# A change to a kernel

A Trainium2 kernel in raw Bass. Each change is traced through the code before it is run; then its result is given, and at the end why.

## The inputs

From the reference program:

~~~python
D_MODEL = 1024
BATCH = 1
SEQ = 256
DEPTH = 2
MEM_LEN = 256
GROUP_WIDTH = D_MODEL // 2
D_MIX = 3 * GROUP_WIDTH
MOBA_HEAD_DIM = 64
MOBA_HEADS = GROUP_WIDTH // MOBA_HEAD_DIM
MOBA_BLOCK = 256
MOBA_TOPK = 3
MOBA_Q_CHUNK = 16
HGRN_HEAD_DIM = 128
HGRN_HEADS = GROUP_WIDTH // HGRN_HEAD_DIM
HGRN_CHUNK = 64
MEM_HEAD_DIM = 128
MEM_HEADS = GROUP_WIDTH // MEM_HEAD_DIM
ROPE_THETA = 500000.0
ROPE_DIM = MOBA_HEAD_DIM // 4
NORM_EPS = 1e-6
IN_COLS = 3 * GROUP_WIDTH + 3 * GROUP_WIDTH + GROUP_WIDTH + D_MIX
CHUNK = 64
RMS_EPS = 1e-6
DN_HEADS = 4
DN_DK = 128
DN_DV = 128
DN_CONV = 4
DN_QKV = 2 * DN_HEADS * DN_DK + DN_HEADS * DN_DV
DN_VAL = DN_HEADS * DN_DV
RET_HEADS = 4
RET_DK = 128
RET_DV = 128
RET_QK = RET_HEADS * RET_DK
RET_VAL = RET_HEADS * RET_DV
ROPE_BASE = 10000.0
GN_EPS = 1e-5
POOL_WINDOWS = (2, 4, 8, 16)
POOL_GROUPS = 4
POOL_GROUP = 128
POOL_WIDTH = POOL_GROUPS * POOL_GROUP
N_BRANCH = 3
D_FF = -(-8 * D_MODEL // (3 * 256)) * 256
def setup_inputs(seed=0):
    out = dict(first_inputs(seed))
    for name, value in second_inputs(seed + 1).items():
        if name != "x":
            out[name + "_2"] = value
    return out
def setup_inputs(seed=0):
    import zlib
    import numpy as np
    out = dict(_drawn_inputs(seed))
    spreads = {}
    factors = {'moba_q_norm': 8.0,
     'moba_k_norm': 8.0,
     'hgrn_o_norm': 3.495,
     'mem_norm_g': 8.0,
     'mem_q_norm': 8.0,
     'mem_k_norm': 8.0,
     'hgrn_lb_logits': 3.122,
     'dn_out_norm_2': 3.759,
     'ret_out_norm_2': 3.28}
    for name, (base, spread) in spreads.items():
        noise = np.random.default_rng([zlib.crc32(name.encode()), seed]).standard_normal(out[name].shape)
        drawn = base * np.exp(spread * noise) if base else spread * noise
        out[name] = __import__('jax').numpy.asarray(drawn.astype(out[name].dtype))
    for name, factor in factors.items():
        out[name] = (out[name] * factor).astype(out[name].dtype)
    return out
~~~

## The kernel

This version passes the check below. Parts that the changes do not touch are left out, as marked.

~~~python
import numpy as np
import concourse.bass as bass
from concourse import mybir
import collections
from contextlib import ExitStack
P = 128
S = 256
TT = S // P
D = 1024
KD = D // P
DEPTH = 2
G = D // 2
MEM = 256
F32_COLS = 512
NH_A, DH_A = 8, 64
NH = 4
# ... lines 17 to 30 left out
CONST_AT = {}
_at = 0
for _n, _w in CONST_WIDTHS:
    CONST_AT[_n] = (_at, _w)
    _at += _w
CONST_COLS = _at
# ... lines 37 to 44 left out
def shape_constants():
# ... lines 46 to 50 left out
    upper = (i[:, None] <= i[None, :])
# ... lines 52 to 141 left out
SPLIT = SPLIT_A | RING_MIX | {f"B{l}.{g}" for l in range(DEPTH) for g in ["M0", "M1"] + [f"F{j}" for j in range(FF_G)] + ["E0", "E1"]}
# ... lines 143 to 167 left out
def mixer_program(nc, w, out):
    F = mybir.dt.float32
    FR = mybir.dt.float32r
# ... lines 171 to 174 left out
    with ctx:
        def sb(name, shape, dt=F):
            return ctx.enter_context(nc.sbuf_tensor(name, shape, dt))
        def sem(name):
            return ctx.enter_context(nc.semaphore(name))
        wt = sb("wt", [P, SLOTS, UNIT_K, F32_COLS])
        wt_byte = nc.sbuf_base - 4 * SLOTS * UNIT_K * F32_COLS
        ARENA = 38400
        arena = sb("arena", [P, ARENA])
        arena_byte = nc.sbuf_base - 4 * ARENA
        x = sb("x", [P, TT, D])
        hT = sb("hT", [P, TT, KD, P])
        hT_byte = nc.sbuf_base - 4 * TT * KD * P
        const = sb("const", [P, CONST_COLS])
        const_byte = nc.sbuf_base - 4 * CONST_COLS
        assert (const_byte - arena_byte) % (4 * LINE) == 0
        cols = sb("cols", [P, COL_A_ROWS + COL_B_ROWS])
        rot = sb("rot", [P, 2, 4, ROT])
        pos = sb("pos", [P, TT], mybir.dt.int32)
        small = sb("small", [P, 512])
        rs_in = sb("rs_in", [P, 40])
        rs_out = sb("rs_out", [P, 40])
        minus_half = sb("minus_half", [P, 32])
        g_qk = sb("g_qk", [P, DEPTH, 2, DH_A])
        a_log = sb("a_log", [P, DEPTH, NH])
# ... lines 200 to 205 stand in the diff
        ident, upper, ones = C("ident"), C("upper"), C("ones")
        level = C("level").rearrange("p (n i) -> p n i", n=len(LEVELS))
        band = C("band").rearrange("p (g b t) -> p g b t", g=4, b=3)
        early_turns = C("causal")[:, P:3 * P]
        upper_lower = const[:, CONST_AT["upper"][0]:CONST_AT["upper"][0] + 4 * P].rearrange("p (t i) -> p t i", t=2)[:, :, 0:P]
        lower = upper_lower[:, 1]
        assert CONST_AT["causal"][0] == CONST_AT["upper"][0] + 2 * P
        decay_c = C("ret_decay").rearrange("p (b h t) -> p b h t", b=2, h=NH)
        def region(at, *shape):
            n = int(np.prod(shape))
            assert at + n <= ARENA
            v = arena[:, at:at + n]
            if len(shape) == 1:
                return v
            names = "abcd"[:len(shape)]
            return v.rearrange(f"p ({' '.join(names)}) -> p {' '.join(names)}",
                               **{c: s for c, s in zip(names[:-1], shape[:-1])})
# ... lines 223 to 256 left out
        b_ml, b_kb, b_kt, b_wt, b_ss, b_vn, b_qd, b_eg = (take(1024), take(1024), take(512), take(512), take(512),
                                                          take(1024), take(512), take(512))
        b_rst, b_gr, b_gm, b_mh = take(1536), take(512), take(1024), take(1024)
        b_tmp, b_mx, b_pw, b_gf = take(1024), take(1024), take(512), take(1024)
        b_turn = take(512)
        assert at <= ARENA, at
        xT3, cT3 = region(b_x, 12, S), region(b_c, 12, S)
        conv = region(b_x, 12, S)
        kT, decT, atT = region(b_x + 1024, TT, NH, P), region(b_x + 2048, TT, NH, P), region(b_c + 2048, TT, NH, P)
# ... lines 266 to 272 stand in the diff
        ktl, wT_, ss_ = region(b_kt, NH, P), region(b_wt, NH, P), region(b_ss, NH, P)
        vn, qd, eg = region(b_vn, TT, NH, P), region(b_qd, NH, P), region(b_eg, NH, P)
        rst, rst_late = region(R2["K"], 2, NH, P), region(R2["Q"], NH, P)
        mx, t8 = region(R2["Q"], 4, S), region(R2["RK"], 8, P)
        g_mp, g_fp = region(b_e + 2048, D), region(b_gf, D)
        pw = region(b_pw, 4, P)
        late_turns = region(b_turn, 4 * P)
        def turn(n):
            v = early_turns[:, (n - 1) * P:n * P] if n < 3 else late_turns[:, (n - 3) * P:(n - 2) * P]
            return v[:, None, :].to_broadcast([P, NH, P])
        xs2 = region(b_e, TT, D)
        sq2 = region(b_e, 2048)
        sg = region(b_tmp, 2, 2, S)
# ... lines 286 to 291 stand in the diff
        mix_hi = [part(f"mix_hi{i}", [b_rst, b_gm][i], UNIT_K, F32_COLS) for i in range(MIX_HI)]
        mix_hT_hi = part("mix_hT_hi", b_tmp, TT, KD, P)
        mix_hT_rest = nc.alloc_sbuf_tensor_at("mix_hT_rest", [P, TT, KD, P], FR, offset=hT_byte)
        first_hi = [part("first_hi0", a_hi, UNIT_K, F32_COLS),
                    nc.alloc_sbuf_tensor_at("first_hi1", [P, UNIT_K, F32_COLS], FR, offset=const_byte + 4 * CONST_AT["cos"][0])]
        assert CONST_AT["ret_decay"][0] - CONST_AT["cos"][0] == UNIT_K * F32_COLS
        out_hi = [part(f"out_hi{i}", at_, UNIT_K, F32_COLS) for i, at_ in enumerate((a_qs, a_km))]
        mem_hi, mem_rest = part("mem_hi", a_PT, TT, KD, P), part("mem_rest", a_memT, TT, KD, P)
        first_hT_hi = part("first_hT_hi", R1["QH"], TT, KD, P)
        final_hi = part("final_hi", R1["QH"], UNIT_K, F32_COLS)
# ... lines 302 to 307 stand in the diff
        mres = region(R2["Q"], TT, D)
        po_hi, po_rest = part("po_hi", R2["K"], 4, S), part("po_rest", R2["PU"], 4, S)
        ret_hi, ret_rest = part("ret_hi", R2["RV"], TT, 4, P), part("ret_rest", R2["RQ"], TT, 4, P)
        dn_hi, dn_rest = part("dn_hi", R2["RG"], TT, 4, P), part("dn_rest", R2["Q"], TT, 4, P)
        sum_hi = [part(f"sum_hi{j}", R2[f"G{4 + j}"], TT, 4, P) for j in range(2)]
        sum_rest = [part(f"sum_rest{j}", R2[f"G{2 + j}"], TT, 4, P) for j in range(2)]
        staged_at = {"B0.RQ": (a_memh, a_memT), "B1.RQ": (R2["V"], R2["RQ"]), "B0.F0": (R2["RV"], R2["PU"]), "B1.F0": (R2["RV"], R2["PU"])}
        staged_raw = {at_: region(at_, UNIT_K, F32_COLS) for ats in staged_at.values() for at_ in ats}
        staged_rest = {at_: part(f"staged_rest{at_}", at_, UNIT_K, F32_COLS) for at_ in staged_raw}
# ... lines 317 to 326 left out
        gp = ctx.enter_context(nc.psum_tensor("gp", [P, 4, F32_COLS], F))
        mp = ctx.enter_context(nc.psum_tensor("mp", [P, 4, F32_COLS], F))
        loaded = {n: sem("loaded_" + n) for n in ("ident", "const", "const2", "gain0", "rows", "rows_b", "x", "mem0", "mem1", "gain1", "early", "late", "ba", "flips", "lower", "masks")}
# ... lines 330 to 342 left out
        def sig(name):
            if name not in named:
                named[name] = sem(name)
            return named[name]
# ... lines 347 to 350 left out
        def bank(step, *dims):
            v = mp[:, STEP_NO[step] % 4]
            if len(dims) == 2:
                n = dims[0] * dims[1]
                return v[:, 0:n].rearrange("p (a b) -> p a b", a=dims[0])
            return v[:, 0:dims[0]] if dims else v
# ... lines 357 to 455 left out
        def _(sp):
            sp.dma_start(const[:, 0:P], w["shape_constants"][:, 0:P]).then_inc(loaded["ident"], 16)
            for t in range(TT):
                sp.dma_start(region(a_S, TT, D)[:, t], w["mem"][0, t * P:(t + 1) * P, :]).then_inc(loaded[f"mem{t}"], 16)
# ... lines 460 to 462 left out
            for u in range(1, len(UNITS)):
                if u == 2:
                    sp.dma_start(x[:, :, :], w["x"][0].rearrange("(t p) d -> p t d", p=P)).then_inc(loaded["x"], 16)
                    for name, src in (("norm_g", "norm_g"), ("mix_pre", "mix_pre_norm_2"), ("ffn_pre", "ffn_pre_norm_2"),
                                      ("lb", "hgrn_lb_logits"), ("pool_scale", "pool_scale_2")):
                        r0, k = COL_A[name]
                        sp.dma_start(small[r0:r0 + DEPTH * k, 0:P], w[src].rearrange("l (k p) -> (l k) p", p=P)).then_inc(loaded["rows"], 16)
                    sp.dma_start(small[0:TAP_ROWS, P:2 * P], w["dn_conv_2"].rearrange("l w (k p) -> (l w k) p", p=P)).then_inc(loaded["rows_b"], 16)
                    for name, src in (("ret_g", "ret_out_norm_2"), ("do_g", "dn_out_norm_2"), ("mq_g", "mem_q_norm"), ("mk_g", "mem_k_norm"),
                                      ("ho_g", "hgrn_o_norm")):
                        r0, k = COL_B[name]
                        sp.dma_start(small[r0:r0 + DEPTH * k, P:2 * P], w[src].rearrange("l (k p) -> (l k) p", p=P)).then_inc(loaded["rows_b"], 16)
                if u == SLOTS + 1:
                    for c0, c1 in ((P, CONST_AT["cos"][0]), (CONST_AT["ret_decay"][0], CONST_AT["inv_freq"][0])):
                        sp.dma_start(const[:, c0:c1], w["shape_constants"][:, c0:c1]).then_inc(loaded["const"], 16)
                    c0 = LATER_AT["lower"][0]
                    sp.dma_start(flips, w["shape_constants"][:, c0:c0 + 2 * P]).then_inc(loaded["flips"], 16)
                    sp.dma_start(pos[:, :], w["positions"][0].rearrange("(t p) -> p t", p=P), allow_slow_non_contiguous=True).then_inc(loaded["gain1"], 16)
                    sp.dma_start(C("inv_freq"), w["shape_constants"][:, CONST_AT["inv_freq"][0]:CONST_COLS]).then_inc(loaded["gain1"], 16)
                    for l in range(DEPTH):
                        for dst, src in ((g_qk[:, l, 0], "moba_q_norm"), (g_qk[:, l, 1], "moba_k_norm"), (a_log[:, l], "dn_A_log_2"),
                                         (dt_bias[:, l], "dn_dt_bias_2")):
                            sp.dma_start(dst, w[src][l:l + 1].to_broadcast([P, dst.shape[1]])).then_inc(loaded["gain1"], 16)
                        sp.dma_start(w_ba[:, l], w["w_in_2"][l, :, BA_COL:BA_COL + 8].rearrange("(k p) n -> p k n", p=P)).then_inc(loaded["ba"], 16)
                if u in STAGED_UNITS:
# ... lines 488 to 494 left out
                    else:
                        sp.wait_ge(w_used, halves_until(last_unit(f"B{l - 1}.F{FF_G - 1}")))
                elif RING_AT[u] >= SLOTS:
                    sp.wait_ge(w_used, halves_until(RING_UNITS[RING_AT[u] - SLOTS]))
                if u == last_unit(f"A{DEPTH - 1}.O1") + SLOTS + 2:
                    c0 = LATER_AT["lower"][0]
                    sp.dma_start(lower, w["shape_constants"][:, c0:c0 + P]).then_inc(loaded["lower"], 16)
                if u == last_unit(f"A{DEPTH - 1}.O1") + 2 * SLOTS + 3:
                    c0 = LATER_AT["turn"][0]
                    for dst, c1 in ((early_turns, c0), (late_turns, c0 + 2 * P)):
                        sp.dma_start(dst, w["shape_constants"][:, c1:c1 + dst.shape[1]]).then_inc(loaded["masks"], 16)
                if u == last_unit(f"A{DEPTH - 1}.O1") + 2 * SLOTS + 2:
                    c0, c1 = CONST_AT["cos"][0], CONST_AT["ret_decay"][0]
                    sp.dma_start(const[:, c0:c1], w["shape_constants"][:, c0:c1]).then_inc(loaded["const2"], 16)
# ... lines 509 to 515 left out
        def _(pe):
            state = {"unit": 0, "step": 0}
            def begin(step, *waits):
                n = STEP_NO[step]
                assert n == state["step"], (step, STEPS[state["step"]])
                state["step"] += 1
                if n >= 4:
                    pe.wait_ge(step_read[n % 4], n // 4)
                for wait in waits:
                    pe.wait_ge(*wait)
            def end(ins):
                ins.then_inc(step_done, 1)
            def transposes(step, tiles, *waits):
                begin(step, *waits)
                for j, tile in enumerate(tiles):
                    last = nc.tensor.transpose(bank(step)[:, P * j:P * j + P], tile, ident)
                end(last)
            def split_part(n, t_range, tile_ready=None, terms=(0, 1, 2)):
# ... lines 534 to 542 left out
                if group in BY_COLUMN:
                    h_hi, h_rest = columns_of(group)
                    for k in range(k1, k1 + nk):
                        for c in range(4):
                            o = group_bank(group, c // 2)[:, S * (c % 2):S * (c % 2) + S]
                            for i, (a, b) in enumerate(((hi, h_hi), (hi, h_rest), (rest, h_hi))):
                                last = nc.tensor.matmul(o, a[:, k, P * c:P * c + P], b[:, :, k0 + k, :],
                                                        start=(k0 + k == 0 and c % 2 == 0 and i == 0),
                                                        stop=(k0 + k == KD - 1 and i == 2), skip_group_check=True)
                else:
                    for t in t_range:
                        if tile_ready is not None:
                            pe.wait_ge(*tile_ready(t))
                        for k in range(k1, k1 + nk):
                            kk = k0 + k
                            s_hi, s_rest = rows_of(group, kk, t)
                            for i in terms:
                                a, b = ((s_hi, hi), (s_hi, rest), (s_rest, hi))[i]
                                last = nc.tensor.matmul(group_bank(group, t), a, b[:, k, :],
# ... lines 562 to 575 left out
            def split_tail(count, between={}, signal=True, banks_of=None, rows=None):
                first = state["unit"]
                state["unit"] += count
                for t in range(TT):
                    for u in range(first, first + count):
# ... lines 581 to 594 left out
                        for n in range(parts_until(u - 1), parts_until(u)):
                            if (t, u - first, "halfway") in between and n > parts_until(u - 1):
                                between[t, u - first, "halfway"]()
                            last = split_part(n, (t,), terms=(2,) if rounded_first else (0, 1, 2))
                            if t == TT - 1:
                                last.then_inc(w_used, 1)
                        if t == 0 and signal and GROUPS[g][0][3:] in ("M0", "O0") and u == last_unit(GROUPS[g][0]):
                            last.then_inc(sig("first_half"), 1)
                    if t == 0 and signal:
                        last.then_inc(sig("first_tile"), 1)
# ... lines 605 to 629 left out
            pe.wait_ge(loaded["ident"], 16)
# ... lines 631 to 652 left out
            for l in range(DEPTH):
# ... lines 654 to 669 left out
                def hg_quad(step, keys, queries):
                    for h in range(NH):
                        last = nc.tensor.matmul(bank(step)[:, P * h:P * h + P], keys(h), queries(h), start=True, stop=True)
# ... lines 673 to 691 left out
                def mem_scores():
                    for h in range(NH):
                        begin(s(f"ms{h}"), read_out(s("kmT0")), read_out(s("kmT1")), read_out(s("qmT0")), read_out(s("qmT1")))
                        for t in range(TT):
                            last = nc.tensor.matmul(bank(s(f"ms{h}"), TT, MEM)[:, t, :].rearrange("p (a b) -> p a b", a=TT),
# ... lines 697 to 701 left out
                def mem_values():
                    for t in range(TT):
                        begin(s(f"om{t}"), *[read_out(s(f"mpt{h}")) for h in range(4)])
                        pe.wait_ge(group_read[GROUP_NO[s("VM")] % 2], GROUP_NO[s("VM")] // 2 + 1)
                        for h in range(NH):
                            for st in range(TT):
                                last = nc.tensor.matmul(bank(s(f"om{t}"))[:, P * h:P * h + P], mprT[:, h, 2 * t + st, :],
                                                        reg("A", "VM")[:, st, P * h:P * h + P], start=(st == 0), stop=(st == 1))
                        end(last)
                def hg_values():
                    for t in range(TT):
                        begin(s(f"hgo{t}"), read_out(s("hg0_0")), read_out(s("hg0_1")), read_out(s("hg8")), read_out(s("ihr")))
                        for h in range(NH):
# ... lines 715 to 717 left out
                            last = nc.tensor.matmul(o, hst[:, t, h, :], reg("A", "IH")[:, t, P * h:P * h + P], start=(t == 0), stop=True)
# ... lines 719 to 723 left out
                def attn_values():
                    for t in range(TT):
                        begin(s(f"oa{t}"), *[read_out(s(f"pt{h}")) for h in range(4, 8)])
                        pe.wait_ge(group_read[GROUP_NO[s("VA")] % 2], GROUP_NO[s("VA")] // 2 + 1)
                        for h in range(8):
                            for st in range(t + 1):
                                last = nc.tensor.matmul(bank(s(f"oa{t}"))[:, DH_A * h:DH_A * (h + 1)],
# ... lines 731 to 785 left out
            for l in range(DEPTH):
# ... lines 787 to 791 left out
                begin(s("ba"), (sig("ba_split"), 1))
                for k in range(KD):
                    for i, h_part in enumerate((mix_hT_hi, mix_hT_rest)):
                        last = nc.tensor.matmul(bank(s("ba"), TT, P)[0:16], w_ba_parts[:, l, k, :], h_part[:, :, k, :],
                                                start=(k == 0 and i == 0), stop=(k == KD - 1 and i == 1))
                end(last)
                split_units(s("Q"), 1)
                begin(s("bat"), read_out(s("ba")))
                for t in range(TT):
                    last = nc.tensor.transpose(bank(s("bat"))[:, 16 * t:16 * t + 16], ba_rows[0:16, P * t:P * t + P], ident[0:16, 0:16])
                end(last)
                split_units(s("Q"), 1)
                split_units(s("K"), 1)
                begin(s("cg"), (sig("gates_ready"), l + 1), (loaded["lower"], 16))
                gcol = small[:, 0:8]
                nc.tensor.matmul(bank(s("cg"))[:, 0:4], upper, gcol[:, 0:4], start=True, stop=True)
# ... lines 808 to 816 stand in the diff
                split_units(s("RV"), 2)
                split_units(s("PU"), 1)
                for j in range(3):
                    for t in range(TT):
                        transposes(s(f"bT{j}{t}"), [conv[:, 4 * j + q, t * P:t * P + P] for q in range(4)],
                                   (sig("conv_done"), 3 * l + j + 1))
                split_units(s("PU"), 1)
                split_units(s("RG"), 1)
# ... lines 825 to 827 left out
                for n in ("mm", "at"):
                    for t in range(TT):
                        begin(s(f"{n}{t}"), read_out(s(f"kT{t}")))
                        for h in range(NH):
                            k_t = kT[:, t, h, :]
                            right = conv[:, h, t * P:t * P + P] if n == "at" else k_t[:, ::-1] if t == 1 else k_t
                            last = nc.tensor.matmul(bank(s(f"{n}{t}"))[:, P * h:P * h + P], k_t, right, start=True, stop=True)
                        end(last)
                split_units(s("DZ"), 1)
                def quad(step, lhs, rhs, *waits):
                    begin(step, *waits)
                    for h in range(NH):
                        last = nc.tensor.matmul(bank(step)[:, P * h:P * h + P], lhs(h), rhs(h), start=True, stop=True)
                    end(last)
# ... lines 842 to 854 left out
                def retention_values():
                    for t in range(TT):
                        begin(s(f"ro{t}"), *[read_out(s(f"rs{i}")) for i in range(3)])
                        for h in range(NH):
# ... lines 859 to 861 left out
                            last = nc.tensor.matmul(o, (rst[:, 0, h, :], rst_late[:, h, :])[t], reg("B", "RV")[:, t, P * h:P * h + P],
                                                    start=(t == 0), stop=True)
                        end(last)
                def pool_means():
                    pu = reg("B", "PU")
                    for i in range(2):
                        begin(s(f"pm{i}"), (loaded["const2"], 16))
                        for q in range(2):
# ... lines 870 to 873 left out
                            last = nc.tensor.matmul(o[:, P:S], pu[:, 1, P * g:P * g + P], band[:, g, 2, :], start=False, stop=True)
                        end(last)
                def pool_mix():
                    for i in range(2):
                        begin(s(f"py{i}"), read_out(s(f"pm{i}")), (loaded["early"], 16 * (l + 1)))
                        for q in range(2):
                            last = nc.tensor.matmul(bank(s(f"py{i}"), 2, S)[:, q, :], pw[:, 2 * i + q, :], mx[:, 2 * i + q, :], start=True, stop=True)
# ... lines 881 to 918 left out
                for h in range(NH):
                    last = nc.tensor.matmul(bank(s("vn1"))[:, P * h:P * h + P], wT_[:, h, :], ss_[:, h, :], start=False, stop=(h == NH - 1),
# ... lines 921 to 927 left out
                for h in range(NH):
                    nc.tensor.matmul(bank(s("do1"))[:, P * h:P * h + P], qd[:, h, :], ss_[:, h, :], start=True, stop=False)
                    last = nc.tensor.matmul(bank(s("do1"))[:, P * h:P * h + P], atT[:, 1, h, :], vn[:, 1, h, :], start=False, stop=True)
# ... lines 931 to 971 left out
        def _(act):
# ... lines 973 to 1023 left out
            act.dma_start(small[0:16, 0:P], w["mem_norm_g"].rearrange("l (k p) -> (l k) p", p=P)).then_inc(loaded["gain0"], 16)
# ... lines 1025 to 1027 left out
            def square_memory(t):
                act.wait_ge(loaded[f"mem{t}"], 16)
# ... lines 1030 to 1045 left out
            for l in range(DEPTH):
# ... lines 1047 to 1083 left out
                if l == 0:
                    act.wait_ge(loaded["x"], 16)
# ... lines 1086 to 1197 left out
            for l in range(DEPTH):
# ... lines 1199 to 1251 left out
                nc.scalar.activation(small[:, 40:48], small[:, 40:48], ACT.Ln, bias=1.0).then_inc(sig("gate_parts"), 1)
# ... lines 1253 to 1277 left out
                act.dma_start(pw, w["pool_w_2"][l].rearrange("g c d -> c g d")).then_inc(loaded["early"], 16)
                act.dma_start(g_fp, w["ffn_post_norm_2"][l:l + 1].to_broadcast([P, D])).then_inc(loaded["late"], 16)
# ... lines 1280 to 1329 left out
                act.dma_start(g_mp, w["mix_post_norm_2"][l:l + 1].to_broadcast([P, D])).then_inc(loaded["late"], 16)
# ... lines 1331 to 1355 left out
                for j in range(FF_G):
# ... lines 1357 to 1359 left out
                    act.wait_ge(*summed(s(f"F{j}")))
# ... lines 1361 to 1374 left out
        def _(dve):
            chain = [0]
            def v(ins):
                chain[0] += 1
                ins.then_inc(v_chain, 1)
                dve.wait_ge(v_chain, chain[0])
# ... lines 1381 to 1383 left out
            def mul(o, i0, i1):
                return nc.vector.tensor_tensor(o, i0, i1, ALU.mult)
            def add(o, i0, i1):
                return nc.vector.tensor_tensor(o, i0, i1, ALU.add)
            def sub(o, i0, i1):
                return nc.vector.tensor_tensor(o, i0, i1, ALU.subtract)
            def ask(src, n, scale, eps, at=0):
                pow_widths.append((at, n))
                nc.vector.tensor_scalar(rs_in[:, at:at + n], src, scale, eps, ALU.mult, ALU.add).then_inc(pow_asked, 1)
# ... lines 1393 to 1400 left out
            def weight_rests(count):
                while halved[0] < count:
                    u, k, nk = PARTS[halved[0]]
                    dve.wait_ge(w_rounded, halved[0] + 1)
                    sub(rest_of(u)[:, k:k + nk, :], raw_of(u)[:, k:k + nk, :], rounded_part(u)[:, k:k + nk, :].bitcast(F))\
                        .then_inc(w_split, 1)
                    halved[0] += 1
            def over(v2, n, d):
                return v2[:, :, None].to_broadcast([P, n, d])
            def head_norm(vw, n, d, gain, scale, eps, tmp2):
# ... lines 1411 to 1413 left out
                v(mul(vw, vw, over(r, n, d)))
                if gain is not None:
                    v(mul(vw, vw, gain))
            def absolute(o, i):
                return nc.vector.scalar_tensor_tensor(o, i, -1.0, i, ALU.mult, ALU.max)
            def copy(o, i):
                return nc.vector.tensor_copy(o, i)
            nc.vector.memset(idle_rows[:, :].bitcast(F), 0.0).then_inc(sig("idle_rows"), 1)
            v(nc.vector.memset(minus_half[:, :], -0.5))
            dve.wait_ge(*computed("colM"))
            evac(copy(cols[:, 0:16], bank("colM", 16)), "colM")
            def gain_memory(t, q):
                dve.wait_ge(*computed(f"memT{2 * t + q}"))
                mul(mem_s[:, t, 4 * q:4 * q + 4, :], bank(f"memT{2 * t + q}", 4, P),
                    col("mem_norm_g", 0)[:, 4 * q:4 * q + 4][:, :, None].to_broadcast([P, 4, P])).then_inc(sig("mem_gained"), 1)
            def rest_of_memory(t, q):
                dve.wait_ge(sig("mem_rounded"), 2 * q + t + 1)
                sub(mem_rest[:, t, 4 * q:4 * q + 4, :], mem_s[:, t, 4 * q:4 * q + 4, :], mem_hi[:, t, 4 * q:4 * q + 4, :].bitcast(F))\
# ... lines 1432 to 1445 left out
            def rotation_angles():
                dve.wait_ge(loaded["ident"], 16)
                dve.wait_ge(loaded["gain1"], 16 * (2 + 4 * DEPTH))
# ... lines 1449 to 1451 left out
                v(nc.vector.tensor_scalar(pf, pos[:, :], 1.0, None, ALU.mult))
                v(mul(ang, pf[:, :, None].to_broadcast([P, 2, ROT]), C("inv_freq")[:, None, :].to_broadcast([P, 2, ROT])))
                v(nc.vector.tensor_scalar(tr, an, float(1 / (2 * np.pi)), ROUND_MAGIC, ALU.mult, ALU.add))
                v(nc.vector.tensor_scalar(tr, tr, ROUND_MAGIC, None, ALU.subtract))
                v(nc.vector.scalar_tensor_tensor(red, tr, -TWO_PI_PARTS[0], an, ALU.mult, ALU.add))
                v(nc.vector.scalar_tensor_tensor(red, tr, -TWO_PI_PARTS[1], red, ALU.mult, ALU.add))
                v(nc.vector.scalar_tensor_tensor(red, tr, -TWO_PI_PARTS[2], red, ALU.mult, ALU.add))
                v(nc.vector.tensor_scalar(red, red, 3.1415925, -3.1415925, ALU.min, ALU.max))
                v(nc.vector.scalar_tensor_tensor(co, red, -1.0, red, ALU.mult, ALU.min))
                nc.vector.tensor_scalar(co, co, float(np.pi / 2), None, ALU.add).then_inc(sig("angles"), 1)
            def zeros():
                dve.wait_ge(sig("rot_ready"), 1)
                v(copy(rot[:, :, 2:4, :], rot[:, :, 0:2, :]))
# ... lines 1465 to 1470 stand in the diff
                evac(mul(dst, bank(step, 4, P), src_gain[:, :, None].to_broadcast([P, 4, P])), step)
            def norm_tile(n, t, dst, meanwhile=None):
                dve.wait_ge(sig("x_sq"), 2 * n + t + 1)
                asked = ask(small[:, 360 + t:361 + t], 1, 1.0 / D, 1e-6)
                if meanwhile is not None:
                    meanwhile()
                r = given(asked)
                nc.vector.tensor_scalar(dst[:, t], x[:, t], r[:, 0:1], None, ALU.mult).then_inc(sig("x_normed"), 1)
            rows_split = [0]
            def h_rest(prefix, gain, t, hi, rest):
                for i in (2 * t, 2 * t + 1):
# ... lines 1482 to 1484 left out
                    for k in range(4):
                        c = 4 * (i % 2) + k
                        ins = nc.vector.scalar_tensor_tensor(rest[:, t, c, :], bank(st, 4, P)[:, k, :], gain[:, c:c + 1],
                                                             hi[:, t, c, :].bitcast(F), ALU.mult, ALU.subtract)
                    evac(ins, st)
            def next_rows(t, n, upcoming, rows_out):
# ... lines 1491 to 1498 left out
                if late_scale and t == 1:
                    dve.wait_ge(sig("x_sq"), 2 * n + TT)
                    r = given(ask(small[:, 360:362], TT, 1.0 / D, 1e-6))
                    copy(row_scale, r).then_inc(sig("x_normed"), TT)
            def scale_memory(l):
                for t in range(TT):
                    mul(mem_s[:, t], mem_hat[:, t], col("mem_norm_g", l)[:, :, None].to_broadcast([P, KD, P])).then_inc(sig("mem_gained"), 1)
            def memory_rests():
                for t in range(TT):
                    dve.wait_ge(sig("mem_rounded"), 4 + t + 1)
                    sub(mem_rest[:, t], mem_s[:, t], mem_hi[:, t].bitcast(F)).then_inc(sig("mem_scaled"), TT)
            for l in range(DEPTH):
# ... lines 1511 to 1516 left out
                if l == 0:
# ... lines 1518 to 1521 left out
                    evac(copy(cols[:, 16:COL_A_ROWS], bank("colA", COL_A_ROWS)[:, 16:COL_A_ROWS]), "colA")
                    dve.wait_ge(*computed("colB"))
                    evac(copy(cols[:, COL_A_ROWS:], bank("colB", COL_B_ROWS)), "colB")
# ... lines 1525 to 1534 left out
                for t in range(TT):
                    dve.wait_ge(sig("first_rounded"), TT * l + t + 1)
                    sub(first_hT_rest[:, t], hT[:, t], first_hT_hi[:, t].bitcast(F)).then_inc(sig("first_split"), 1)
                if l == 0:
                    r = rstd(small[:, 364:366], 2, 1.0 / D, 1e-6)
                    copy(small[:, 504:506], r).then_inc(sig("mem_rstd"), 1)
# ... lines 1541 to 1546 left out
                mul(km, km, over(given(asked), 8, P)).then_inc(sig("km_normed"), 1)
# ... lines 1548 to 1582 left out
                nc.vector.tensor_tensor_scan(cum.rearrange("p h s -> p (h s)"), restart, etmp.rearrange("p h s -> p (h s)"),
                                             0.0, ALU.mult, ALU.add).then_inc(sig("hg_factors"), 1)
                dve.wait_ge(sig("hg_factors"), 9 * l + 1)
                def diff(n):
                    m = 2 ** (n - 1)
                    ends = cum.rearrange("p h (c i) -> p h c i", i=64)[:, :, :, 63:64].rearrange("p h c o -> p h (c o)")
                    if n <= 6:
                        b = cum.rearrange("p h (b m) -> p (h b) m", m=2 * m)
                        dv = dtmp.rearrange("p h (b m) -> p (h b) m", m=2 * m)
                        sub(dv, b, b[:, :, m - 1:m].to_broadcast([P, 1024 // (2 * m), 2 * m])).then_inc(sig("hg_diff"), 1)
                    else:
                        c4 = cum.rearrange("p h (c i) -> p (h c) i", i=64)
                        d4 = dtmp.rearrange("p h (c i) -> p (h c) i", i=64)
                        if n == 7:
                            v(copy(d4[:, 1::2, :], c4[:, 1::2, :]))
                            sub(d4[:, 0::2, :], c4[:, 0::2, :], c4[:, 0::2, 63:64].to_broadcast([P, 8, 64])).then_inc(sig("hg_diff"), 1)
                        else:
# ... lines 1600 to 1606 left out
                            sub(d5[:, :, 0, :], c5[:, :, 0, :], two.to_broadcast([P, NH, 64])).then_inc(sig("hg_diff"), 1)
# ... lines 1608 to 1675 left out
                if l == 0:
                    dve.wait_ge(loaded["flips"], 16)
# ... lines 1678 to 1694 left out
                mul(qm, qm, over(given(asked), 8, P)).then_inc(sig("qm_normed"), 1)
# ... lines 1696 to 1703 left out
                for h in range(NH):
# ... lines 1705 to 1707 left out
                    nc.vector.tensor_scalar(mxv, mxv, P ** -0.5, None, ALU.mult).then_inc(sig("mem_max"), 1)
# ... lines 1709 to 1793 left out
            for l in range(DEPTH):
# ... lines 1795 to 1798 left out
                def add_result(names, gain, n, upcoming=(), rows_out=None):
# ... lines 1800 to 1813 left out
                    for t in range(TT):
# ... lines 1815 to 1828 left out
                        nc.vector.scalar_tensor_tensor(x[:, t], mres[:, t], r[:, 0:1], x[:, t], ALU.mult, ALU.add).then_inc(sig("x_tile"), 1)
# ... lines 1830 to 1835 left out
                def convolve(j):
                    dve.wait_ge(*group_in("QKV"[j]))
                    for d in (1, 2, 3):
                        if d > 1:
                            v(ins)
                        for k in range(4 * j, 4 * j + 4):
                            ins = nc.vector.scalar_tensor_tensor(cT3[:, k, d:], xT3[:, k, 0:S - d], taps[:, 3 - d, k:k + 1], cT3[:, k, d:],
                                                                 ALU.mult, ALU.add)
# ... lines 1844 to 1846 left out
                copy(ba_rows[0:16, 0:P], bank(s("ba"), S)[0:16, 0:P])
                evac(copy(ba_rows[0:16, P:S], bank(s("ba"), S)[0:16, S - 1:P - 1:-1]), s("ba"))
# ... lines 1849 to 1851 left out
                ba_rest = small[:, 112:128].rearrange("p (t h) -> p t h", t=2)
                v(copy(ba_rest, ba[:, :, 8:16]))
                v(add(small[:, 24:32].rearrange("p (t h) -> p t h", t=2), ba[:, :, 0:4], ba_rest[:, :, 0:4]))
                v(add(ba_rest[:, :, 4:8], ba_rest[:, :, 4:8], dt_bias[:, l][:, None, :].to_broadcast([P, 2, 4])))
                evac(add(small[:, 104:112].rearrange("p (t h) -> p t h", t=2), ba[:, :, 4:8], ba_rest[:, :, 4:8]), s("bat"))
                absolute(small[:, 32:40], small[:, 104:112]).then_inc(sig("ba_in"), 1)
                dve.wait_ge(sig("gate_parts"), l + 1)
# ... lines 1859 to 1866 stand in the diff
                dve.wait_ge(*computed(s("cg")))
                v(copy(small[:, 56:64], bank(s("cg"))[:, 0:8]))
                evac(sub(small[:, 64:72], bank(s("cg"))[:, 8:16], small[:, 56:64]), s("cg"))
                dve.wait_ge(*computed(s("gb0")))
                evac(sub(decay[:, 0], bank(s("gb0"), NH, P), over(small[:, 56:60], NH, P)), s("gb0"))
                dve.wait_ge(*computed(s("gb1")))
                v(sub(decay[:, 1], bank(s("gb1"), NH, P), over(small[:, 60:64], NH, P)))
                nc.vector.scalar_tensor_tensor(decay, decay, -1.0, decay, ALU.mult, ALU.min).then_inc(sig("decay_in"), 1)
# ... lines 1875 to 1887 left out
                mul(kv, kv, over(r[:, 8:16], 8, P)).then_inc(sig("dn_normed"), 1)
                v(nc.vector.tensor_scalar(q_scale, r[:, 0:8], P ** -0.5, None, ALU.mult))
                v(nc.vector.scalar_tensor_tensor(q_square, q_scale, 1.0 / P, q_scale, ALU.mult, ALU.mult))
# ... lines 1891 to 1894 left out
                v(mul(vv, vv, over(small[:, 16:24], 8, P)))
                dve.wait_ge(sig("decay_exp"), l + 1)
                v(mul(decay_b.rearrange("p t h i -> p (t h) i"), decay.rearrange("p t h i -> p (t h) i"), over(small[:, 16:24], 8, P)))
                v(mul(decT[:, 0], decay[:, 0], upper[:, None, :].to_broadcast([P, NH, P])))
                v(mul(decT[:, 1], decay[:, 1], lower[:, ::-1][:, None, :].to_broadcast([P, NH, P])))
                dve.wait_ge(*read_out(s("gb1")))
                v(mul(ktl, kv[:, 0:4, :], over(small[:, 88:92], NH, P)))
                v(mul(small[:, 152:156], small[:, 20:24], small[:, 84:88]))
                v(mul(kb, kv[:, 4:8, :], over(small[:, 152:156], NH, P)))
# ... lines 1904 to 1906 left out
                ident4 = ident[:, None, :].to_broadcast([P, NH, P])
                dve.wait_ge(loaded["masks"], 16 * 2)
                def level_parts(n):
                    return mul(ml, both_m, level[:, n, :][:, None, :].to_broadcast([P, NH, P]))
# ... lines 1911 to 1915 left out
                v(nc.vector.copy_predicated(both_m, upper.bitcast(mybir.dt.uint32)[:, None, :].to_broadcast([P, NH, P]), late_m[:, :, ::-1]))
# ... lines 1917 to 1921 left out
                v(sub(left_inv, ident4, ml))
# ... lines 1923 to 1925 left out
                evac(sub(both_inv, ident4, bank(s("mi"), NH, P)), s("mi"))
# ... lines 1927 to 1929 left out
                for n in range(len(LEVELS)):
# ... lines 1931 to 1935 left out
                    if n > 0:
# ... lines 1937 to 1942 left out
                        else:
                            for t in range(TT):
                                mul(invT[:, t], both_inv, upper_lower[:, t][:, None, :].to_broadcast([P, NH, P])).then_inc(sig("inverse"), 1)
                    if n < 6:
                        rests_until(18 + 2 * n)
                    if n == 0:
                        dve.wait_ge(loaded["const2"], 16)
# ... lines 1950 to 1967 left out
                    if n == 4:
# ... lines 1969 to 1974 left out
                        for i in range(2):
                            dve.wait_ge(sig("po_rounded"), 2 * l + i + 1)
                            for q in range(2):
                                ins = nc.vector.scalar_tensor_tensor(po_rest[:, 2 * i + q, :], bank(s(f"py{i}"), 2, S)[:, q, :],
# ... lines 1979 to 2010 left out
                for t in range(TT):
                    st = s(f"oT_r{t}")
                    dve.wait_ge(sig("ret_rounded"), 2 * l + t + 1)
                    for q in range(4):
                        ins = nc.vector.scalar_tensor_tensor(ret_rest[:, t, q, :], bank(st, 4, P)[:, q, :], col_b("ret_g", l)[:, q:q + 1],
# ... lines 2016 to 2049 left out
                dve.wait_ge(loaded["late"], 16 * 2 * (l + 1))
# ... lines 2051 to 2055 left out
                for j in range(FF_G):
# ... lines 2057 to 2063 left out
                    for t in range(TT):
                        ins = nc.vector.scalar_tensor_tensor(sg[:, j % 2, t], group_bank(n, t)[:, S:2 * S], row_scale[:, t:t + 1],
# ... lines 2066 to 2103 left out
~~~

## The check

Each version is built for the chip and then run in the instruction-level simulator with its race detector on. The run must end, and the outputs must be finite and agree with the reference within bounds. A version can fail by a data race, a semaphore race, a deadlock, NaN or inf, wrong values, a read of memory that it has not written, or a refusal by the build. The simulator fills memory that was never written with NaN and refuses most reads of bytes that still belong to an earlier tile.

## Change 1, to the kernel above

~~~diff
--- before.py
+++ after.py
@@ -200,6 +200,7 @@
         dt_bias = sb("dt_bias", [P, DEPTH, NH])
         w_ba = sb("w_ba", [P, DEPTH, KD, 8])
         w_ba_parts = sb("w_ba_parts", [P, DEPTH, KD, 16], FR)
+        gate_parts = sb("gate_parts", [P, 16], FR)
         def C(name):
             at, width = CONST_AT[name]
             return const[:, at:at + width]
@@ -266,7 +267,6 @@
         both_m, late_m = region(b_c + 1024, NH, P), region(b_c + 1536, NH, P)
         invT = region(b_e, TT, NH, P)
         both_inv, turned_inv, left_inv, yl = (region(b_e + 1024 + 512 * i, NH, P) for i in range(4))
-        gbc = region(b_ml, 8, P)
         ba_rows = region(b_e + 2048, S)
         decay = region(R2["G3"], TT, NH, P)
         ml, decay_b, kb = region(b_ml, NH, P), region(b_ml + 512, TT, NH, P), region(b_kb + 512, NH, P)
@@ -286,6 +286,7 @@
         def part(name, at, *shape):
             assert at + int(np.prod(shape)) <= ARENA
             return nc.alloc_sbuf_tensor_at(name, [P, *shape], FR, offset=arena_byte + 4 * at)
+        ones_r = nc.alloc_sbuf_tensor_at("ones_r", [P, P], FR, offset=const_byte + 4 * CONST_AT["ones"][0])
         idle_rows = part("idle_rows", a_o, F32_COLS)
         wt_rest = nc.alloc_sbuf_tensor_at("wt_rest", [P, SLOTS, UNIT_K, F32_COLS], FR, offset=wt_byte)
         wt_hi = [part(f"wt_hi{i}", [b_x + 2048, b_c + 1024, b_ml, b_kt][i], UNIT_K, F32_COLS) for i in range(SLOTS)]
@@ -302,6 +303,7 @@
         first_hT_rest = nc.alloc_sbuf_tensor_at("first_hT_rest", [P, TT, KD, P], FR, offset=hT_byte)
         gated_hi = [part(f"gated_hi{j}", R1[g], TT, 4, P) for j, g in enumerate(("QA", "VM", "QM"))]
         gated_rest = [part(f"gated_rest{j}", R1[f"Z{j}"], TT, 4, P) for j in range(3)]
+        gate_steps = part("gate_steps", b_ml, 2, TT, NH, P)
         hT_hi, hT_rest = part("hT_hi", R2["V"], TT, KD, P), part("hT_rest", R2["RQ"], TT, KD, P)
         hid_hi, hid_rest = part("hid_hi", R2["RV"], FF_G, 2, S), part("hid_rest", R2["RV"] + FF_G * 2 * S, FF_G, 2, S)
         assert R2["RV"] + 2 * FF_G * 2 * S <= b_x + 2048 and b_kt + 2048 <= b_qd
@@ -808,9 +810,9 @@
                 nc.tensor.matmul(bank(s("cg"))[:, 4:8], lower, gcol[:, 4:8], start=True, stop=True)
                 end(nc.tensor.matmul(bank(s("cg"))[:, 8:16], ones, gcol, start=True, stop=True))
                 for t in range(TT):
-                    begin(s(f"gb{t}"), (sig("gates_ready"), l + 1))
-                    for h in range(NH):
-                        last = nc.tensor.matmul(bank(s(f"gb{t}"))[:, P * h:P * h + P], gbc[:, NH * t + h, :], upper if t == 0 else lower[:, ::-1], start=True, stop=True)
+                    begin(s(f"gb{t}"), (sig("gate_steps"), l + 1))
+                    for i in range(2):
+                        last = nc.tensor.matmul(bank(s(f"gb{t}"), NH, P), ones_r[:, :], gate_steps[:, i, t], start=(i == 0), stop=(i == 1))
                     end(last)
                 split_units(s("K"), 1)
                 split_units(s("V"), 2)
@@ -1465,6 +1467,7 @@
                 dve.wait_ge(loaded["const"], 16 * 2)
                 dve.wait_ge(loaded["ba"], 16 * DEPTH)
                 v(copy(w_ba_parts[:, :, :, 0:8], w_ba[:, :, :, :]))
+                v(copy(ones_r[:, :], ones))
                 sub(w_ba_parts[:, :, :, 8:16], w_ba[:, :, :, :], w_ba_parts[:, :, :, 0:8].bitcast(F)).then_inc(sig("ba_split"), 1)
             def normed_T(step, src_gain, dst):
                 dve.wait_ge(*computed(step))
@@ -1859,8 +1862,19 @@
                 gates = small[:, 0:8]
                 gates2 = gates.rearrange("p (t h) -> p t h", t=2)
                 v(nc.vector.scalar_tensor_tensor(gates, small[:, 104:112], 0.0, small[:, 40:48], ALU.max, ALU.add))
-                v(nc.vector.scalar_tensor_tensor(gates2, gates2, -1.0, small[:, 48:52][:, None, :].to_broadcast([P, 2, 4]), ALU.mult, ALU.mult))
-                copy(gbc, gates[:, :, None].to_broadcast([P, 8, P])).then_inc(sig("gates_ready"), 1)
+                nc.vector.scalar_tensor_tensor(gates2, gates2, -1.0, small[:, 48:52][:, None, :].to_broadcast([P, 2, 4]), ALU.mult, ALU.mult)\
+                    .then_inc(sig("gates_ready"), 1)
+                dve.wait_ge(sig("gates_ready"), l + 1)
+                gate_hi = gate_parts[:, 0:8]
+                v(copy(gate_hi, gates))
+                v(sub(gate_parts[:, 8:16], gates, gate_hi.bitcast(F)))
+                dve.wait_ge(loaded["lower"], 16)
+                for i in range(2):
+                    values = gate_parts[:, 8 * i:8 * i + 8].bitcast(F).rearrange("p (t h) -> p t h", t=TT)
+                    for t in range(TT):
+                        steps = upper_lower[:, t] if t == 0 else upper_lower[:, t, ::-1]
+                        ins = mul(gate_steps[:, i, t], steps[:, None, :].to_broadcast([P, NH, P]), over(values[:, t], NH, P))
+                ins.then_inc(sig("gate_steps"), 1)
                 rests_until(7)
                 convolve(0)
                 rests_until(8)
~~~

### Trace

1. Hunks in order.
 - New SBUF tensor `gate_parts` [P,16] FR, 64 bytes per partition.
 - `gbc` (b_ml, 1024 floats) goes.
 - `ones_r` is an FR view at the bytes of constant `ones`.
 - `gate_steps` is FR at b_ml, 2·2·4·128 = 2048 floats.
 - The `gb0` and `gb1` matmuls use `ones_r` stationary and `gate_steps[:, i, t]` moving, two per bank instead of four, and wait on the new semaphore `gate_steps`.
 - DVE gets an in-place `copy(ones_r, ones)`.
 - The DVE gate code drops the gbc copy, moves `gates_ready` to the gates instruction, splits the gates, waits on `loaded["lower"]`, and writes four products.

2. Algebra. The old form gave out[m, 128h+i] = sum over k of gates[k, 4t+h]·step_t[k, i], the same for every m. The new form gives sum over k of 1·(hi+rest)[k, 4t+h]·step_t[k, i]. The column order of `bank(step, NH, P)` is "(a b)", so h is major with stride 128, as before. For t=0 the steps are `upper_lower[:, 0]`, columns 0 to 127 of the upper constant. For t=1 they are `upper_lower[:, 1, ::-1]`, which is `lower[:, ::-1]`, since `lower = upper_lower[:, 1]`. The values agree.

3. Precision. Does FR lose the gates? `gate_hi` is the rounded gate. The second part is `gates - gate_hi.bitcast(F)`, rounded again, so the lost piece is a rounding of a remainder. The steps are 0 or 1 by their use as masks, so products keep representable values, and 1.0 in `ones_r` is exact. Both parts go into the sum, i=0 with start and i=1 with stop. `w_ba_parts` uses the same two-term scheme on weights. The error is far below what a decay exponent would show.

4. Operand shapes. `values` for i=1 is columns 8 to 15 as [P,2,4]; `values[:, t]` is [P,4], and `over(…, 4, 128)` gives [P,4,128]. Steps broadcast to the same shape, and the output `gate_steps[:, i, t]` is [P,4,128]. The matmul has a 128x128 stationary, 512 moving columns and 512 fp32 outputs, exactly one 2 KiB bank, which is the limit the Trainium skill's PSUM page states for one matmul. Both operands are FR, and every written part is written through an FR view by DVE. Start on i=0 covers the whole bank, and i=1 adds to all of it.

5. Footprint of `gate_steps`. b_ml and b_kb are consecutive `take(1024)` calls, so 2048 floats fill b_ml and b_kb and end where b_kt begins. The second half is newly written at this point. Who holds it? `decay_b` covers b_ml+512 to b_kb+512, and `kb` covers b_kb+512 to b_kb+1024. Both are written by DVE well after `dve.wait_ge(*computed(s("gb1")))`, when PE has finished reading `gate_steps`. `ml` is written later still. `wt_hi[2]` is at b_ml with UNIT_K·512 = 2048 floats, exactly the same extent. In layer 1 PE's reads of its previous contents precede step `bat` of layer 1, which DVE has waited for. The old `gbc` already overwrote half of that tensor at the same place. No printed access to b_kb falls between the write and `gb1`; omitted ACT lines cannot be checked.

6. The DVE chain. The gates op increments `gates_ready`; DVE waits for l+1: 1, then 2. It is the only printed increment, one per layer, so the waits are unambiguous. `v(copy(gate_hi, gates))` completes before the sub reads `gate_hi`, and the sub is chained before the products read both halves. The four products write disjoint 512-float blocks, and the last carries the increment. Does one increment cover the other three? The Trainium skill's TensorE page gives the DVE queue as strict FIFO, and its VectorE page says the next op does not start until the pipe empties for a held or drained op; the four outputs all start at partition 0 in SBUF, and nothing reads them on DVE. The kernel uses this pattern in `h_rest`, where only the last of four writes goes to `evac`. The increment closes it.

7. PE side. `cg` waits `(sig("gates_ready"), l + 1)` and reads `gcol`, which the gates op wrote before its increment. `gb0` and `gb1` wait `(sig("gate_steps"), l + 1)`: 1 in layer 0, 2 in layer 1. DVE's layer 1 write comes after it waited for layer 0's `gb1`. Ring banks keep the `step_read` waits of `begin`.

8. Deadlock through `loaded["lower"]`? DVE now waits before `rests_until(7)`. SP issues that DMA at u = last(A1.O1)+SLOTS+2, after waiting `w_used` for the ring unit SLOTS before u. If the two RQ units are the first of B0 and staged outside the ring, u is ring position O1+4 and the wait is for A1.O1's last unit, done long before `bat`. If RQ comes later, the wait is for the second B0 unit, whose rest would have to be made before the DVE wait; the lines that show it (the order tables, 787 to 791, and 1849 to 1851) are left out. The staging of B0.RQ in A memory regions, and of B1.RQ in R2["V"], a region written by V, fits only RQ first. So the wait is met. In layer 1 the count is already 16.

9. `ones_r`. Offset const_byte + 4·CONST_AT["ones"][0], the same bytes that `ones` names. `const` is loaded to 32 before the copy, and columns from P to `cos` are in it. The gap between `upper` and `causal` is one block of P, where `ones` would fit; the table is left out. The copy rewrites 1.0 in place, element for element, so source and destination overlap totally and not by a shift. Is another engine reading `ones` then? The only printed reader is `cg` in B, which follows `gates_ready`, later on DVE than the copy. Readers in omitted A lines cannot be judged. The later DMAs write `cos` to `ret_decay`, the `lower` block and the turns at `causal`+P, none of them `ones`. So the FR contents stay.

10. Names. The tensor `gate_parts` shares its name with `sig("gate_parts")`, and `gate_steps` likewise. `sig("idle_rows")` and `part("idle_rows", …)` already coexist in one build, which closes the collision for `gate_steps`, also made by `part`; for `gate_parts`, made by `sb`, the shared name is likely harmless. One semaphore is added; the total is not formable. `gate_parts` is allocated after `const`, so `const_byte`, `arena_byte` and the LINE assertion are unchanged.

11. Removed reads. PE no longer reads `upper` and `lower` in `gb`; DVE reads them instead, and `lower` is guarded by its own wait. `upper` came with `const`, waited for earlier on DVE. The block `lower` is not rewritten afterwards: `early_turns` begins at causal+P.

12. Weighing. No fault is established. The riskiest new access is the write to b_kb through `gate_steps`; it matches the extent of `wt_hi[2]`, and the following writers wait on `computed(s("gb1"))`. The residual risks are an unseen reader of `ones` during the in-place copy and an unseen user of b_kb. The forecast is that the version passes.

Verdict before the run: it passes the check (chance of passing: 83 in 100).

### Result

The version read memory that it had not written, or went out of bounds.

~~~text
RuntimeError: Attempt to read data for sbuf tensor const (id: 10) accessed memory that's potentially conflicting with
  - ones_r_49 (line 289, 
~~~

## Trying a fix

The message refuses a read through `const` because its bytes conflict with `ones_r`; it is cut inside that entry, so the reading instruction is not shown. Change 1 places `ones_r` on the bytes of the constant `ones`, and `zeros` writes it there with `v(copy(ones_r[:, :], ones))`. From then on the bytes belong to `ones_r`, although their value is still 1.0. The `cg` matmul later reads `ones` through `const`; it is a certain printed offender, and left-out readers are possible. The repair gives `ones_r` bytes that no reader of `const` touches. Retyping `cg` alone would leave unseen readers. `w_ba` has 2·8·8 = 128 floats, exactly P, and its last printed reads are the copy and `sub` in `zeros`. No other new alias shows this slip: `gate_steps` is read only through itself before its bytes are rewritten.

~~~diff
--- before.py
+++ after.py
@@ -200,4 +200,5 @@
         dt_bias = sb("dt_bias", [P, DEPTH, NH])
         w_ba = sb("w_ba", [P, DEPTH, KD, 8])
+        w_ba_byte = nc.sbuf_base - 4 * DEPTH * KD * 8
         w_ba_parts = sb("w_ba_parts", [P, DEPTH, KD, 16], FR)
         gate_parts = sb("gate_parts", [P, 16], FR)
@@ -287,5 +288,6 @@
             assert at + int(np.prod(shape)) <= ARENA
             return nc.alloc_sbuf_tensor_at(name, [P, *shape], FR, offset=arena_byte + 4 * at)
-        ones_r = nc.alloc_sbuf_tensor_at("ones_r", [P, P], FR, offset=const_byte + 4 * CONST_AT["ones"][0])
+        assert DEPTH * KD * 8 == P
+        ones_r = nc.alloc_sbuf_tensor_at("ones_r", [P, P], FR, offset=w_ba_byte)
         idle_rows = part("idle_rows", a_o, F32_COLS)
         wt_rest = nc.alloc_sbuf_tensor_at("wt_rest", [P, SLOTS, UNIT_K, F32_COLS], FR, offset=wt_byte)
@@ -1468,6 +1470,7 @@
                 dve.wait_ge(loaded["ba"], 16 * DEPTH)
                 v(copy(w_ba_parts[:, :, :, 0:8], w_ba[:, :, :, :]))
+                sub(w_ba_parts[:, :, :, 8:16], w_ba[:, :, :, :], w_ba_parts[:, :, :, 0:8].bitcast(F)).then_inc(sig("ba_split"), 1)
+                dve.wait_ge(sig("ba_split"), 1)
                 v(copy(ones_r[:, :], ones))
-                sub(w_ba_parts[:, :, :, 8:16], w_ba[:, :, :, :], w_ba_parts[:, :, :, 0:8].bitcast(F)).then_inc(sig("ba_split"), 1)
             def normed_T(step, src_gain, dst):
                 dve.wait_ge(*computed(step))
~~~

`const` keeps sole ownership of `ones`, so `cg` and any left-out reader find bytes that `const` wrote. `ones_r` takes over `w_ba` after both DMA loads and after `sub`, which DVE now awaits through `ba_split`; PE reaches it only after `gate_steps`. No space or semaphore is added. The new risks are a left-out read of `w_ba` and a second call of `zeros`, both unlikely. A hidden reader of the b_kb bytes, or a fault in the gate products, weighs more. Chance of passing: 80 in 100.

The patched version passed the check.

The run confirms that `const` and `ones_r` no longer conflict once `ones_r` has the bytes of `w_ba`; the patched version was not run on a chip. The patch cures the overlap and keeps both gate terms, but gives up `w_ba` after the split. "Retyping `cg` alone would leave unseen readers" guesses at left-out lines: such readers are possible, not shown. No run tested the added `ba_split` wait alone.

## Why change 1 failed

The rule comes from the check's statement: most reads are refused when their bytes still belong to an earlier tile. It goes by the tensor that last wrote the bytes, so equal values and a correct order do not help. Before the change no printed tensor lay over `ones`, which protected the `cg` read.

A chip has no such names. Going by the name `ones`, whose values are set in left-out lines, the failing version puts 1.0 over 1.0 at the same addresses, and `cg` is ordered after the copy, so the values would be the same (not run). On the printed lines only the checker objects.

The trace in hindsight. Step 9 went wrong. It found the aliasing, and even named the reader: "The only printed reader is `cg` in B, which follows `gates_ready`". It then closed on order and equal values, assuming that matching bytes make a read through `const` legal. The `cg` line, unchanged by the diff, still passed `ones`, and that line beside the `ones_r` allocation showed the fault before the run. Step 12 carried the slip on: its "No fault is established" and its forecast were wrong, and it listed only an unseen reader of `ones` during the copy, not the printed read after it. `first_hi1` lies over `cos` in the same way, but a DMA through `const` rewrites that block, signalled by `const2`; nothing printed does so for `ones`.

Step 6 also leaned on the pipe emptying. The Trainium skill's VectorE page says a next op that is not held starts earlier, and that the DRAIN is no visibility fence. What remains of its support is the queue's strict FIFO and the same pattern in `h_rest`, in a version that passes. The patched version keeps those four products unchanged.

To carry over. When a change lays a second tensor over part of an existing one and writes it, list every later read of those bytes through the old name, unchanged lines included; under this checker, which refuses most such reads, each should either switch to the new name or follow a rewrite through the old name, even if the bytes hold the same value. Otherwise the second tensor needs bytes of its own, or bytes that are no longer read through their old name, as in the repair.
